# A change to a kernel

A Trainium2 kernel in Tile for eight cores. Each change is traced through the code before it is run; then its result is given, and at the end why.

## The inputs

From the reference program:

~~~python
D_MODEL = 1024
BATCH = 1
SEQ = 256
DEPTH = 1
CHUNK = 64
MIX_W = D_MODEL
POOL_W = MIX_W // 2
CONV_W = MIX_W - POOL_W
POOL_WINDOWS = (2, 4, 8, 16)
N_POOL_GROUPS = len(POOL_WINDOWS)
POOL_GROUP_W = POOL_W // N_POOL_GROUPS
N_CONV_GROUPS = 4
CONV_K = 3
IN_PROJ_W = POOL_W + 3 * CONV_W
MEM_LEN = 256
N_XHEADS = 4
XHEAD_DIM = D_MODEL // N_XHEADS
N_EXPERTS = 32
TOP_K = 4
D_FF = D_MODEL
SWIGLU_LIMIT = 7.0
SWIGLU_ALPHA = 1.702
EXPERT_BLOCK = 256
RMS_EPS = 1e-5
kernel_name = "hybrid_pool_conv_xattn_moe_encoder"
_drawn_inputs = setup_float32
def setup_float32(seed: int = 0) -> dict:
    key = jax.random.key(0)
    ks = jax.random.split(key, 24)
    f32 = jnp.float32
    nrm = lambda k, shape, scale: jax.random.normal(k, shape, f32) * scale
    gain = lambda k, shape: 1.0 + 0.05 * jax.random.normal(k, shape, f32)
    L = DEPTH
    return {
        "x": jax.random.normal(ks[0], (BATCH, SEQ, D_MODEL), f32),
        "mem": jax.random.normal(ks[1], (BATCH, MEM_LEN, D_MODEL), f32),
        "g_mix": gain(ks[2], (L, D_MODEL)),
        "w_in": nrm(ks[3], (L, D_MODEL, IN_PROJ_W), D_MODEL ** -0.5),
        "w_pool": nrm(ks[4], (L, N_POOL_GROUPS, POOL_GROUP_W, POOL_GROUP_W), POOL_GROUP_W ** -0.5),
        "pool_scale": 1.0 + 0.1 * jax.random.normal(ks[5], (L, POOL_W), f32),
        "conv_w": nrm(ks[6], (L, CONV_K, CONV_W), CONV_K ** -0.5),
        "w_out": nrm(ks[7], (L, MIX_W, D_MODEL), MIX_W ** -0.5),
        "g_xattn": gain(ks[8], (L, D_MODEL)),
        "g_mem": gain(ks[9], (L, D_MODEL)),
        "w_q": nrm(ks[10], (L, D_MODEL, D_MODEL), D_MODEL ** -0.5),
        "w_k": nrm(ks[11], (L, D_MODEL, D_MODEL), D_MODEL ** -0.5),
        "w_v": nrm(ks[12], (L, D_MODEL, D_MODEL), D_MODEL ** -0.5),
        "w_o": nrm(ks[13], (L, D_MODEL, D_MODEL), D_MODEL ** -0.5),
        "g_moe": gain(ks[14], (L, D_MODEL)),
        "w_router": nrm(ks[15], (L, D_MODEL, N_EXPERTS), D_MODEL ** -0.5),
        "b_router": nrm(ks[16], (L, N_EXPERTS), 0.01),
        "w_gate_up": nrm(ks[17], (L, N_EXPERTS, D_MODEL, 2 * D_FF), D_MODEL ** -0.5),
        "b_gate_up": nrm(ks[18], (L, N_EXPERTS, 2 * D_FF), 0.01),
        "w_down": nrm(ks[19], (L, N_EXPERTS, D_FF, D_MODEL), D_FF ** -0.5),
        "b_down": nrm(ks[20], (L, N_EXPERTS, D_MODEL), 0.01),
        "g_final": gain(ks[21], (D_MODEL,)),
    }
def setup_float32(seed=0):
    import zlib
    import numpy as np
    out = dict(_drawn_inputs(seed))
    spreads = {}
    factors = {'g_xattn': 3.219,
     'g_mem': 4.112,
     'b_gate_up': 35.745,
     'b_down': 40.721,
     'g_moe': 2.812,
     'b_router': 7.214}
    for name, (base, spread) in spreads.items():
        noise = np.random.default_rng([zlib.crc32(name.encode()), seed]).standard_normal(out[name].shape)
        drawn = base * np.exp(spread * noise) if base else spread * noise
        out[name] = __import__('jax').numpy.asarray(drawn.astype(out[name].dtype))
    for name, factor in factors.items():
        out[name] = (out[name] * factor).astype(out[name].dtype)
    return out
def setup_inputs():
    return {k: jnp.asarray(v).astype(jnp.bfloat16) for k, v in setup_float32(0).items()}
~~~

## The kernel

This version passes the check below. Parts that the changes do not touch are left out, as marked.

~~~python
from contextlib import ExitStack
import concourse.bass as bass
import concourse.tile as tile
from concourse import mybir
from concourse.replica_groups import get_hbm_peer
BF = mybir.dt.bfloat16
F16 = mybir.dt.float16
F32 = mybir.dt.float32
I32 = mybir.dt.int32
I8 = mybir.dt.int8
I16 = mybir.dt.int16
ALU = mybir.AluOpType
ACTF = mybir.ActivationFunctionType
AX = mybir.AxisListType
ET = mybir.EngineType
EPS = 1e-5
CAP = 64
OV = CAP
U1, U2 = 2.0 ** -16, 2.0 ** -14
DEPTH = 4
RING = 28
PIECES = ((0, 512), (512, 768), (768, 1024))
OUTS = tuple((c, c + 256) for c in range(0, 1024, 256))
# ... lines 24 to 39 left out
def kernel(tc, ins, outs):
    nc = tc.nc
    out = outs[0]
    PE, DVE, ACT, POOL, SP = nc.tensor, nc.vector, nc.scalar, nc.gpsimd, nc.sync
    pid_sp = SP.partition_id()
    pid_v = DVE.partition_id()
    groups = [list(range(8))]
    def bc(ap, dim, n):
        a = ap.unsqueeze(dim)
        shape = list(a.shape)
        shape[dim] = n
        return a.broadcast_to(shape)
# ... lines 52 to 58 left out
    ):
        def big(shape=(128, 512), dt=F32, name="big"):
            return ps.tile(list(shape), dt, name=name, tag="big", bufs=2)
        def res(shape=(128, 512), dt=F32, name="res"):
            return ps.tile(list(shape), dt, name=name, tag="res", bufs=2)
        def misc(shape=(128, 512), dt=F32, name="misc"):
            return ps.tile(list(shape), dt, name=name, tag="misc", bufs=2)
        def gu(shape=(128, 512), dt=F32, name="gu"):
            return ps.tile(list(shape), dt, name=name, tag="gu", bufs=2)
        def slot():
            return ring.tile([128, 2048], BF, name="w")
        rowi = kp.tile([128, 256], F32, name="rowi")
        coli = kp.tile([128, 1], F32, name="coli")
        pi = kp.tile([128, 1], I32, name="pi")
        veca = kp.tile([32, 128], BF, name="veca")
        vecb = kp.tile([64, 128], BF, name="vecb")
        wtab = kp.tile([128, 8], F32, name="wtab")
        negh = kp.tile([128, 2], F32, name="negh")
        DVE.memset(veca[:], 0.0)
        DVE.memset(vecb[:], 0.0)
        x = slot()[:].rearrange("p (a d) -> p a d", a=2)
        for tt in range(2):
            ACT.dma_start(out=x[:, tt, :], in_=ins["x"][0, tt * 128:(tt + 1) * 128, :])
        ACT.dma_start(out=vecb[32:33, :], in_=ins["pool_scale"][0:1, :])
        ACT.dma_start(out=vecb[33:36, 0:64], in_=ins["conv_w"][0])
        POOL.iota(rowi[:], [[1, 256]], base=0, channel_multiplier=0, allow_small_or_imprecise_dtypes=True)
        POOL.iota(coli[:], [[1, 1]], base=0, channel_multiplier=1, allow_small_or_imprecise_dtypes=True)
        POOL.iota(pi[:], [[1, 1]], base=0, channel_multiplier=1)
        for i in range(4):
            POOL.memset(wtab[:, 2 * i:2 * i + 2], float(2 ** (i + 1)))
        wi = slot()[:].rearrange("p (k n) -> p k n", k=8)
        w_in_v = ins["w_in"][0].rearrange("(k p) (s n) -> p k s n", p=128, s=4)
        for k2 in range(4):
            ks = slice(k2 * 2, k2 * 2 + 2)
            for kk in range(2):
                SP.dma_start(out=wi[:, k2 * 2 + kk, :].rearrange("p (s n) -> p s n", s=4),
                             in_=w_in_v[:, k2 * 2 + kk, :, bass.ds(pid_sp * 64, 64)])
        wpl = kp.tile([128, 128], BF, name="wpl")
        POOL.dma_start(out=veca[0:8, :], in_=ins["g_mix"][0].rearrange("(r c) -> r c", c=128))
        POOL.dma_start(out=wpl[0:64, :], in_=ins["w_pool"][0, 0])
        mem = slot()[:].rearrange("p (a d) -> p a d", a=2)
        for tt in range(2):
            POOL.dma_start(out=mem[:, tt, :], in_=ins["mem"][0, tt * 128:(tt + 1) * 128, :])
        gmm = kp.tile([128, 8], BF, name="gmm")
        POOL.dma_start(out=gmm[:], in_=ins["g_mem"][0].rearrange("(p k) -> p k", k=8))
        POOL.dma_start(out=vecb[24:32, :], in_=ins["g_moe"][0].rearrange("(r c) -> r c", c=128))
        wkv = slot()[:].rearrange("p (a k n) -> p a k n", a=2, k=8)
        wkk, wvv = wkv[:, 0, :, :], wkv[:, 1, :, :]
        SP.dma_start(out=wkk, in_=ins["w_k"][0].rearrange("(p k) n -> p k n", k=8))
        wo2 = slot()
        wop, woc = wo2[:, 0:1024], wo2[:, 1024:2048]
        SP.dma_start(out=wop, in_=ins["w_out"][0, bass.ds((pid_sp // 2) * 128, 128), :])
        SP.dma_start(out=woc[0:64, :], in_=ins["w_out"][0, bass.ds(pid_sp * 64 + 512, 64), :])
        SP.dma_start(out=wvv, in_=ins["w_v"][0].rearrange("(p k) n -> p k n", k=8))
        wqq = slot()[:].rearrange("p (k n) -> p k n", k=8)
        SP.dma_start(out=wqq, in_=ins["w_q"][0].rearrange("(k p) n -> p k n", p=128))
        woo = slot()[:].rearrange("p (k n) -> p k n", k=2)
        SP.dma_start(out=woo, in_=ins["w_o"][0].rearrange("(k p) n -> p k n", p=128))
        gxa = kp.tile([128, 1024], BF, name="gxa")
        grow = kp.tile([33, 1024], BF, name="grow")
        POOL.dma_start(out=grow[0:1, :], in_=ins["g_xattn"][0:1, :])
        wr = kp.tile([128, 8, 32], BF, name="wr")
        gmr = kp.tile([128, 8], BF, name="gmr")
        POOL.dma_start(out=wr[:], in_=ins["w_router"][0].rearrange("(p k) n -> p k n", k=8))
        POOL.dma_start(out=gmr[:], in_=ins["g_moe"][0].rearrange("(p k) -> p k", k=8))
        brt = kp.tile([32, 32], BF, name="brt")
        POOL.dma_start(out=brt[:], in_=bc(ins["b_router"][0, :], 0, 32))
        bgu = kp.tile([128, 2048], BF, name="bgu")
        res_r = kp.tile([64, 1024], BF, name="res_r")
        res_l = kp.tile([64, 32], BF, name="res_l")
        gfin = kp.tile([32, 1024], BF, name="gfin")
        POOL.dma_start(out=grow[32:33, :], in_=ins["g_final"][:].unsqueeze(0))
        T1 = kp.tile([128, 8, 2, 256], BF, name="T1")
        T2 = kp.tile([128, 8, 2, 256], BF, name="T2")
        pb_ = kp.tile([128, 4096], I16, name="partb")[:].bitcast(BF)
        rb_ = kp.tile([128, 4096], I16, name="recvb")[:].bitcast(BF)
        ab_ = kp.tile([128, 2112], I16, name="gathb")[:].bitcast(BF)
        kv = kp.tile([128, 1536], I16, name="kv")
        kvb, kvh = kv[:].bitcast(BF), kv[:].bitcast(F16)
        kT = kvb.rearrange("p (s c) -> p s c", s=2)[:, :, 0:512].rearrange("p s (b m) -> p s b m", b=2)
        vv = kvh.rearrange("p (s c) -> p s c", s=2)[:, :, 512:768].rearrange("p s (a d) -> p s a d", a=2)
        part1 = pb_[:, 0:3072].rearrange("p (a d) -> p a d", a=2)
        recv1 = rb_[:, 0:3072].rearrange("p (a d) -> p a d", a=2)
        hn2a = ab_[:, 0:1536]
        part3 = pb_[:, 0:1024].bitcast(F16)
        recv3 = rb_[:, 0:1024].bitcast(F16)
        part5 = [pb_[:, 2 * a:2 * b].rearrange("p (a d) -> p a d", a=2) for a, b in PIECES]
        recv5 = [rb_[:, 2 * a:2 * b].rearrange("p (a d) -> p a d", a=2) for a, b in PIECES]
# ... lines 147 to 150 left out
        hn2r = kp.tile([128, 2048], I16, name="hn2r")[:].bitcast(BF)
        outs_ = hn2r[0:32, 0:1024]
        hn3s = hn2r[0:32, 0:1056]
        ident = kp.tile([128, 128], BF, name="ident")
        identf = kp.tile([128, 128], F32, name="identf")
        identh = kp.tile([128, 128], F16, name="identh")
        band = kp.tile([128, 2, 256], BF, name="band")
        inv = kp.tile([128, 256], F32, name="inv")
        pidf = kp.tile([128, 1], F32, name="pidf")
        winf = kp.tile([128, 1], F32, name="winf")
        gTa = kp.tile([128, 32], F32, name="gTa")
        gT = kp.tile([128, 64], F32, name="gT")
        sel = kp.tile([128, 2, 128], BF, name="sel")
        selx = kp.tile([128, 2, 128], BF, name="selx")
        sel3 = kp.tile([128, 128], BF, name="sel3")
        tri = kp.tile([128, 128], BF, name="tri")
        ones = kp.tile([128, 128], BF, name="ones")
        onef = kp.tile([128, 128], F32, name="onef")
        esel = kp.tile([128, 4, CAP], BF, name="esel")
        wrf = kp.tile([128, 8, 32], F32, name="wrf")
        brf = kp.tile([32, 32], F32, name="brf")
        zero = kp.tile([128, 32], BF, name="zero")
        DVE.memset(zero[:], 0.0)
        DVE.memset(ones[:], 1.0)
        DVE.memset(negh[:], -0.5)
        DVE.tensor_scalar(ident[:], rowi[:, 0:128], coli[:, 0:1], None, ALU.is_equal)
        DVE.tensor_copy(identf[:], ident[:])
        p16 = wk.tile([128, 2], I32, name="p16")
        pm16 = wk.tile([128, 2], F32, name="pm16")
        pxo = wk.tile([128, 1], F32, name="pxo")
        def sel_columns(m, c):
            for t in range(2):
                o = m[:, t, :].rearrange("p (g a t) -> p g a t", a=2, t=16)[:, :, t, :]
                DVE.tensor_scalar(o, bc(rowi[:, 0:16], 1, 4), c, None, ALU.is_equal)
        DVE.tensor_single_scalar(p16[:, 0:1], pi[:], 15, ALU.bitwise_and)
        DVE.tensor_single_scalar(p16[:, 1:2], pi[:], 31, ALU.bitwise_and)
        DVE.tensor_copy(pm16[:], p16[:])
        POOL.memset(sel[:], 0.0)
        POOL.memset(selx[:], 0.0)
        DVE.tensor_scalar(sel3[:].rearrange("p (g t) -> p g t", t=32), bc(rowi[:, 0:32], 1, 4), pm16[:, 1:2], None, ALU.is_equal)
        DVE.tensor_copy(identh[:], ident[:])
        DVE.tensor_copy(pidf[:], rowi[:, bass.ds(pid_v, 1)])
        DVE.tensor_copy(winf[:], wtab[:, bass.ds(pid_v, 1)])
        cnt = wk.tile([128, 256], F32, name="cnt", tag="kb", bufs=10)
        DVE.tensor_scalar(cnt[:, 0:128], rowi[:, 0:128], 1.0, winf[:, 0:1], ALU.add, ALU.min)
        dd = wk.tile([128, 256], F32, name="dd", tag="kb", bufs=10)
        m2 = wk.tile([128, 256], F32, name="m2", tag="kb", bufs=10)
# ... lines 198 to 200 left out
        m1 = wk.tile([128, 128], F32, name="m1", tag="kb", bufs=10)
        DVE.memset(band[:, 0, 144:256], 0.0)
        DVE.tensor_copy(band[:, 0, 128:144], m2[:, 128:144])
        def row_square(src, ss, tt):
            jk = wk.tile([128, 1024], BF, name="jk")
            ACT.activation(jk[:], src[:, tt, :], ACTF.Square, accum_out=ss[:, tt:tt + 1])
        def rows_finish(ss, name):
            ms = wk.tile([128, 2], F32, name=name + "_ms")
            POOL.tensor_scalar(ms[:], ss[:], 1.0 / 1024, EPS, ALU.mult, ALU.add)
            r = wk.tile([128, 2], F32, name=name + "_r")
            POOL.tensor_tensor(r[:], ms[:], negh[:], ALU.pow)
            return r
        def raw_transpose(src, cols=lambda row, kt: row[:, kt * 128:(kt + 1) * 128]):
            pts = [(big, misc)[h % 2]((128, 2, 256), BF, name="pt") for h in range(4)]
            for kt in range(8):
                for tt in range(2):
                    PE.transpose(pts[kt % 4][:, kt // 4, tt * 128:(tt + 1) * 128], cols(src[:, tt, :], kt), ident[:])
            return pts
        def gained(pts, gain, dst):
            for kt in range(8):
                p = pts[kt % 4][:, kt // 4, :]
                g = gain[:, kt:kt + 1]
                ACT.activation(dst[:, kt, 0, :], p, ACTF.Copy, scale=g)
                DVE.scalar_tensor_tensor(dst[:, kt, 1, :], p, g, dst[:, kt, 0, :], ALU.mult, ALU.subtract)
        def warm(n, f=misc, into=None):
            src = T1[:, 7:8, :, :].rearrange("p a h t -> p (a h t)")
            if into is None:
                pw = f(name="pwarm")
                for _ in range(n):
                    PE.matmul(pw[:], ident[:], src, start=True, stop=True)
            else:
                for _ in range(n):
                    PE.matmul(into, zero[:], src, start=False, stop=False, skip_group_check=True)
        DVE.scalar_tensor_tensor(m1[:], dd[:, 0:128], 0.0, cnt[:, 0:128], ALU.is_equal, ALU.mult)
        DVE.tensor_tensor(band[:, 0, 0:128], m2[:, 0:128], m1[:], ALU.subtract)
        cc = stack.enter_context(tc.collective(replica_groups=groups, sems=14, shared_outs=[rb_, ab_, kv[:]]))
        def warm_early(n):
            pw = gu(name="pwarm")
            for _ in range(n):
                PE.matmul(pw[:, 0:128], ident[:], ident[:], start=True, stop=True)
        warm_early(18)
        xpt = raw_transpose(x)
# ... lines 243 to 246 left out
        xss = wk.tile([128, 2], F32, name="x_ss")
# ... lines 248 to 252 left out
        DVE.tensor_scalar(inv[:, 16:256], rowi[:, 16:256], 0.0, inv[:, 15:16], ALU.mult, ALU.add)
        gained(xpt, gTa, T1[:])
        rx = rows_finish(xss, "x")
        pin = [gu((128, 256), name="pin") for _ in range(2)]
        for kt in range(8):
            for hl in range(2):
                for tt in range(2):
                    PE.matmul(pin[tt][:], T1[:, kt, hl, tt * 128:(tt + 1) * 128], wi[:, kt, :],
                              start=kt == 0 and hl == 0, stop=kt == 7 and hl == 1)
        pvb = misc((128, 64), BF, name="pvb")
        PE.transpose(pvb[:], vecb[:], ident[0:64, 0:64])
        POOL.tensor_copy(wpl[64:128, :], wpl[0:64, :])
        POOL.tensor_copy(woc[64:128, :], woc[0:64, :])
        uu = wk.tile([128, 2, 2, 64], BF, name="u")
        zg = wk.tile([128, 2, 128], F32, name="zg", tag="kb", bufs=10)
        gcs = wk.tile([128, 2, 64], F32, name="gcs")
# ... lines 269 to 278 left out
        warm(4, big)
        pd = misc((64, 256), name="pd")
        for hl in range(2):
            PE.matmul(pd[:], uu[:, 0, hl, :], band[:, 0, :], start=hl == 0, stop=False)
# ... lines 283 to 287 left out
        d2 = wk.tile([128, 256], BF, name="d2")
        ACT.copy(d2[0:64, :], pd[:])
        DVE.tensor_tensor(d2[64:128, :], pd[:], d2[0:64, :], ALU.subtract)
        pp = misc((128, 256), name="pp")
        PE.matmul(pp[:], wpl[:], d2[:], start=True, stop=True)
        warm(4, gu)
        zc = wk.tile([64, 256], F32, name="zc", tag="kb", bufs=10)
        ACT.activation(zc[:], pz[0:64, :], ACTF.Copy, scale=gT[0:64, 35:36])
        gbT = wk.tile([64, 256], F32, name="gbT", tag="kb", bufs=10)
        ACT.copy(gbT[:], pz[64:128, :])
        ypf = wk.tile([128, 256], F32, name="ypf", tag="kb", bufs=10)
        yp = wk.tile([128, 2, 256], BF, name="yp", tag="kb", bufs=10)
        DVE.scalar_tensor_tensor(ypf[:], pp[:], gT[:, 32:33], inv[:], ALU.mult, ALU.mult)
        ACT.copy(yp[:, 0, :], ypf[:])
        mss = wk.tile([128, 2], F32, name="m_ss")
        row_square(mem, mss, 0)
        DVE.scalar_tensor_tensor(zc[:, 1:256], pz[0:64, 0:255], gT[0:64, 34:35], zc[:, 1:256], ALU.mult, ALU.add)
        DVE.scalar_tensor_tensor(zc[:, 2:256], pz[0:64, 0:254], gT[0:64, 33:34], zc[:, 2:256], ALU.mult, ALU.add)
        DVE.tensor_tensor(yp[:, 1, :], ypf[:], yp[:, 0, :], ALU.subtract)
        DVE.tensor_tensor(zc[:], zc[:], gbT[:], ALU.mult)
        yc = wk.tile([128, 256], BF, name="yc")
        ACT.copy(yc[0:64, :], zc[:])
        row_square(mem, mss, 1)
        DVE.tensor_tensor(yc[64:128, :], zc[:], yc[0:64, :], ALU.subtract)
        DVE.tensor_scalar(gT[:, 24:32], gT[:, 24:32], 32.0, None, ALU.mult)
        DVE.scalar_tensor_tensor(pxo[:], pidf[:], -16.0, coli[:], ALU.mult, ALU.add)
        sel_columns(selx, pxo[:, 0:1])
        sel_columns(sel, pm16[:, 0:1])
        pbs = []
        for tt in range(2):
            ts_ = slice(tt * 128, (tt + 1) * 128)
            for h in range(2):
                pb = (big, gu)[tt](name="pb")
                hs = slice(h * 512, (h + 1) * 512)
                PE.matmul(pb[:], yp[:, 0, ts_], wop[:, hs], start=True, stop=False)
                PE.matmul(pb[:], yp[:, 1, ts_], wop[:, hs], start=False, stop=False)
                pbs.append((pb, ts_, hs))
        for pb, ts_, hs in pbs:
            PE.matmul(pb[:], yc[:, ts_], woc[:, hs], start=False, stop=True)
        gmf = kp.tile([128, 8], F32, name="gmf")
        POOL.tensor_copy(gmf[:], gmm[:])
        rm = rows_finish(mss, "m")
        for i, (pb, ts_, hs) in enumerate(pbs):
            tt, h = i // 2, i % 2
            hi = part1[:, tt, h * 512:(h + 1) * 512].bitcast(F16)
            ACT.copy(hi, pb[:])
            lo = wk.tile([128, 512], BF, name="lo", tag="kb", bufs=10)
            DVE.tensor_tensor(lo[:], pb[:], hi, ALU.subtract)
            POOL.tensor_scalar(part1[:, tt, 1024 + h * 256:1024 + (h + 1) * 256].bitcast(I8), lo[:], 1 / U1, 0.0, ALU.mult, ALU.add)
        for h in range(2):
            pgx = misc(name="pgx")
            PE.matmul(pgx[:], ones[0:1, :], grow[0:1, h * 512:(h + 1) * 512], start=True, stop=True)
            ACT.activation(gxa[:, h * 512:(h + 1) * 512], pgx[:], ACTF.Copy, scale=32.0)
        hist = []
        def load_chunk(e, i):
            t = slot()
            for a in (range(2) if (e, i) != (3, 11) else range(3)):
                o = t[:, (a % 2) * 1024:(a % 2 + 1) * 1024]
                if i < 8:
                    src = ins["w_gate_up"][0, e, i * 128:(i + 1) * 128, a * 1024:(a + 1) * 1024]
                elif e < 3:
                    src = ins["w_down"][0, e, (i - 8) * 256 + a * 128:(i - 8) * 256 + (a + 1) * 128, :]
                elif i < 10:
                    r = (i - 8) * 512 + a * 256
                    src = ins["w_down"][0, e, r:r + 256, 0:512].rearrange("(k p) d -> p k d", p=128)
                    o = o.rearrange("p (k d) -> p k d", k=2)
                else:
                    c = 512 + (i - 10) * 256
                    k0, k1 = ((0, 4), (4, 8))[a] if i == 10 else ((0, 4), (4, 6), (6, 8))[a]
                    src = ins["w_down"][0, e, k0 * 128:k1 * 128, c:c + 256].rearrange("(k p) d -> p k d", p=128)
                    o = t[:, k0 * 256:k1 * 256].rearrange("p (k d) -> p k d", k=k1 - k0)
                d = SP.dma_start(out=o, in_=src)
                if len(hist) >= DEPTH:
                    tc.add_manual_dep(d.ins, hist[-DEPTH].ins.name,
# ... lines 362 to 365 left out
        A2A = "R (S t) a d -> S (R t) a d"
        AG = "R (a t) d -> S (R t) a d"
        if True:
            s1, s2, s3, s4, s5, s6, s7, s8, s9, s10, s11, s12, s13, s14 = cc.sems
            def a2a(dst, src, sem, pat=A2A, buf=None):
                n = cc.remote_dma_broadcast_einops(dst, src, remote_sem=sem, rearrange=pat, sizes={"t": 16})
                cc.wait_inc(sem, n, acquire=[rb_ if buf is None else buf])
            def ag(dst, src, sem):
                n = cc.remote_dma_broadcast_einops(dst, src, remote_sem=sem, repeat=AG, sizes={"t": 16})
                cc.wait_inc(sem, n, acquire=[dst])
            a2a(recv1.bitcast(I16), part1.bitcast(I16), s1)
            POOL.memset(onef[:], 1.0)
            pr = [res(name="pr") for _ in range(2)]
            for h in range(2):
                for tt in range(2):
                    PE.matmul(pr[h][:], selx[:, tt, :], x[:, tt, h * 512:(h + 1) * 512], start=tt == 0, stop=False,
                              skip_group_check=True)
            mpt = raw_transpose(mem, lambda row, kt: row.rearrange("t (p k) -> t k p", k=8)[:, kt, :])
            dgs = []
            for tt in range(2):
                dg = wk.tile([128, 128], F32, name="dg", bufs=2)
                DVE.tensor_scalar(dg[:], identf[:], rm[:, tt:tt + 1], None, ALU.mult)
                dgs.append(dg)
            gained(mpt, gmf, T2[:])
            pk = gu((128, 256), name="pk")
            for i in range(16):
                kt, hl = i // 2, i % 2
                PE.matmul(pk[:], wkk[:, kt, :], T2[:, kt, hl, :], start=i == 0, stop=i == 15)
            pvs = [big((128, 128), name="pvv") for _ in range(2)]
            def rows_square(pr, n, name):
                ss = [wk.tile([128, 1], F32, name=name + "_ss%d" % h) for h in range(2)]
                for h in range(2):
                    jk = wk.tile([128, 512], BF, name="jkq", tag="kb", bufs=10)
                    ACT.activation(jk[0:n, :], pr[h][0:n, :], ACTF.Square, accum_out=ss[h][0:n, :])
                ms = wk.tile([128, 1], F32, name=name + "_ms")
                DVE.tensor_scalar(ms[0:n, :], ss[0][0:n, :], ss[1][0:n, 0:1], 1024 * EPS, ALU.add, ALU.add)
                r = wk.tile([128, 1], F32, name=name + "_r")
                POOL.tensor_tensor(r[0:n, :], ms[0:n, :], negh[0:n, 0:1], ALU.pow)
                return r
            warm(2)
            los = {}
            for h in range(2):
                for tt in range(2):
                    lo = los[h, tt] = wk.tile([128, 512], BF, name="lo", tag="kb", bufs=10)
                    DVE.tensor_scalar(lo[:], recv1[:, tt, 1024 + h * 256:1024 + (h + 1) * 256].bitcast(I8),
                                      U1, None, ALU.mult)
            for hl in range(2):
                for h in range(2):
                    for tt in range(2):
                        r = los[h, tt][:] if hl else recv1[:, tt, h * 512:(h + 1) * 512].bitcast(F16)
                        PE.matmul(pr[h][:], sel[:, tt, :], r, start=False, stop=hl == 1 and tt == 1, skip_group_check=True)
            prb = misc((128, 256), name="prb")
            for tt in range(2):
                PE.matmul(prb[:, tt * 128:(tt + 1) * 128], onef[:], dgs[tt][:], start=True, stop=True)
            for mt in range(2):
                for i in range(16):
                    kt, hl = i // 2, i % 2
                    PE.matmul(pvs[mt][:], T2[:, kt, hl, mt * 128:(mt + 1) * 128], wvv[:, kt, :], start=i == 0, stop=i == 15)
            warm(16, gu)
            r1 = rows_square(pr, 128, "h1")
            hgt = wk.tile([128, 2, 512], F32, name="hg")
# ... lines 427 to 431 left out
            for h in range(2):
                hs = slice(h * 512, (h + 1) * 512)
                lo = wk.tile([128, 512], BF, name="lo", tag="kb", bufs=10)
# ... lines 435 to 438 left out
            rmb = wk.tile([128, 256], F32, name="rmb", tag="kb", bufs=10)
            DVE.tensor_copy(rmb[:], prb[:])
            kf = wk.tile([128, 256], F32, name="kf", tag="kb", bufs=10)
# ... lines 442 to 454 left out
            qT = kp.tile([128, 2, 2, 128], BF, name="qT")
            hT = [T1[:, 4 * i:4 * i + 4, :, :].rearrange("p k h t -> p (k h t)")[:, 0:1024].bitcast(dt).rearrange("p (k t) -> p k t", k=8)
                  for i, dt in enumerate((F16, BF))]
            los = []
            for h in range(2):
                lo = wk.tile([128, 512], BF, name="lo", tag="kb", bufs=10)
# ... lines 461 to 463 left out
            for hl in range(2):
                for h in range(2):
                    pt = (big, misc)[h]((128, 4, 128), (F16, BF)[hl], name="ptq")
                    for k4 in range(4):
                        c = slice(k4 * 128, (k4 + 1) * 128)
# ... lines 469 to 484 left out
            terms = [(dt_, a, b) for a, b in ((0, 0), (0, 1), (1, 0)) for dt_ in range(2)]
            for i, (dt_, a, b) in enumerate(terms):
                PE.matmul(psc[:], qT[:, dt_, a, :], kT[:, dt_, b, :], start=i == 0, stop=i == 5)
            warm(4, gu)
            nm = wk.tile([128, 1], F32, name="nm")
            sm = wk.tile([128, 1], F32, name="sm")
            rs = wk.tile([128, 1], F32, name="rs")
            DVE.tensor_reduce(nm[:], psc[:], AX.X, ALU.max, negate=True)
            pe_ = wk.tile([128, 256], F16, name="pe")
            ACT.activation(pe_[:], psc[:], ACTF.Exp, bias=nm[:, 0:1], accum_out=sm[:, 0:1])
            ppt = misc((128, 2, 128), F16, name="ppt")
            for mt in range(2):
                PE.transpose(ppt[:, mt, :], pe_[:, mt * 128:(mt + 1) * 128], identh[:])
            warm(1, gu)
            pT = kp.tile([128, 2, 128], F16, name="pT")
            DVE.tensor_copy(pT[:], ppt[:])
            DVE.reciprocal(rs[:], sm[:])
            po = misc((128, 2, 128), name="po")
            for dt_ in range(2):
                for mt in range(2):
                    PE.matmul(po[:, dt_, :], vv[:, dt_, mt, :], pT[:, mt, :], start=mt == 0, stop=mt == 1)
            warm(1, gu)
            oT = wk.tile([128, 2, 128], F16, name="oT")
            DVE.tensor_copy(oT[:, 0, :], po[:, 0, :])
            ACT.copy(oT[:, 1, :], po[:, 1, :])
            for h in range(2):
                pb = (big, gu)[h](name="pb3")
                for kt in range(2):
                    PE.matmul(pb[:], oT[:, kt, :], woo[:, kt, h * 512:(h + 1) * 512], start=kt == 0, stop=kt == 1)
                o = part3[:, h * 512:(h + 1) * 512]
                if h == 0:
                    DVE.tensor_scalar(o, pb[:], rs[:, 0:1], None, ALU.mult)
                else:
                    ACT.activation(o, pb[:], ACTF.Copy, scale=rs[:, 0:1])
            a2a(recv3, part3, s3, "R (S t) d -> S (R t) d")
            POOL.tensor_scalar(tri[:], rowi[:, 0:128], coli[:, 0:1], None, ALU.is_gt)
            POOL.tensor_scalar(wrf[:], wr[:], 32.0, None, ALU.mult)
            POOL.tensor_tensor(wrf[:], wrf[:], bc(gmr[:], 2, 32), ALU.mult)
            POOL.tensor_copy(brf[:], brt[:])
            POOL.memset(bgu[:], 0.0)
            POOL.dma_start(out=bgu[0:4, :], in_=ins["b_gate_up"][0])
            bdn = grow[0:4, :]
            POOL.dma_start(out=bdn, in_=ins["b_down"][0])
            for h in range(2):
                pgf = misc(name="pgf")
                PE.matmul(pgf[:], ones[32:33, :], grow[32:33, h * 512:(h + 1) * 512], start=True, stop=True)
                DVE.tensor_scalar(gfin[:, h * 512:(h + 1) * 512], pgf[0:32, :], 32.0, None, ALU.mult)
            for e in range(4):
                DVE.tensor_scalar(esel[:, e, :], rowi[:, 0:CAP], 0.0, coli[:, 0:1], ALU.mult, ALU.add)
                DVE.tensor_scalar(esel[:, e, :], esel[:, e, :], float(e), None, ALU.is_equal)
            def bias_gate_up(e, pgu):
                for o, dst in zip((0, 1024), pgu):
                    for ft in range(8):
                        PE.matmul(dst[:, ft * CAP:(ft + 1) * CAP], bgu[:, o + ft * 128:o + (ft + 1) * 128], esel[:, e, :],
                                  start=ft == 0, stop=False, skip_group_check=True)
            warm(4, big)
            for h in range(2):
                PE.matmul(pr[h][:], sel3[:], recv3[:, h * 512:(h + 1) * 512], start=False, stop=True, skip_group_check=True)
            h2 = wk.tile([32, 1024], F32, name="h2")
            DVE.tensor_copy(h2[:, 0:512], pr[0][0:32, :])
            ACT.copy(h2[:, 512:1024], pr[1][0:32, :])
            warm(2, big)
            p3 = misc((128, 8, 32), name="p3")
            for kt in range(8):
                PE.transpose(p3[:, kt, :], h2[:].rearrange("t (p k) -> t k p", k=8)[:, kt, :], identf[0:32, 0:32])
# ... lines 550 to 552 left out
            warm(1, big)
            pl = misc((32, 32), name="pl")
            for kt in range(8):
                PE.matmul(pl[:], h3T[:, kt, :], wrf[:, kt, :], start=kt == 0, stop=kt == 7)
            ACT.activation(hn3s[:, 0:1024], h2[:], ACTF.Copy, scale=r2[:, 0:1])
            warm(2, big)
# ... lines 559 to 561 left out
            lg = wk.tile([32, 32], F32, name="lg")
            DVE.scalar_tensor_tensor(lg[:], pl[:], r2[:, 0:1], brf[:], ALU.mult, ALU.add)
            m8 = wk.tile([32, 8], F32, name="m8")
            DVE.max(m8[:], lg[:])
            nm0 = wk.tile([32, 1], F32, name="nm0")
            DVE.tensor_scalar(nm0[:], m8[:, 0:1], -1.0, None, ALU.mult)
            ex = wk.tile([32, 32], F32, name="ex")
            ACT.activation(ex[:], lg[:], ACTF.Exp, bias=nm0[:, 0:1])
            em = wk.tile([32, 32], F32, name="em")
            es = wk.tile([32, 1], F32, name="es")
            DVE.scalar_tensor_tensor(em[:], lg[:], m8[:, 3:4], ex[:], ALU.is_ge, ALU.mult, accum_out=es[:])
            er = wk.tile([32, 1], F32, name="er")
# ... lines 574 to 578 left out
            POOL.tensor_tensor(res_r[32:64, :], h2[:], res_r[0:32, :], ALU.subtract)
            extra = T2[:].rearrange("p k h t -> p (k h t)")[:, 2048:4096].rearrange("p (a d) -> p a d", a=2)
            myg = wk.tile([128, 2, 4], F32, name="myg")
            DVE.tensor_copy(myg[:], hn3a[:, :, bass.ds(pid_v * 4 + 1024, 4)])
            msk = wk.tile([128, 2, 4], BF, name="msk")
            DVE.tensor_scalar(msk[:], myg[:], 0.0, None, ALU.is_gt)
            warm(2, big)
            ppos = misc((128, 2, 4), name="ppos")
            PE.matmul(ppos[:, 0, :], tri[:], msk[:, 0, :], start=True, stop=True)
            PE.matmul(ppos[:, 1, :], ones[:], msk[:, 0, :], start=True, stop=False)
            PE.matmul(ppos[:, 1, :], tri[:], msk[:, 1, :], start=False, stop=True)
            warm(2, big)
            pos = wk.tile([128, 2, 4], F32, name="pos")
            DVE.tensor_scalar(pos[:], msk[:], -1024.0, 1024.0, ALU.mult, ALU.add)
            DVE.tensor_tensor(pos[:], pos[:], ppos[:], ALU.add)
            mska = wk.tile([128, 2, 32], BF, name="mska")
            mxf = wk.tile([128, 1], F32, name="mxf")
            mxi = wk.tile([128, 1], I32, name="mxi")
            P = wk.tile([128, 2, 4, CAP], BF, name="P", tag="kb", bufs=10)
            for tt in range(2):
                DVE.tensor_tensor(P[:, tt, :, :], bc(rowi[:, 0:CAP], 1, 4),
                                  bc(pos[:, tt, :], 2, CAP), ALU.is_equal)
            xg = T2[:].rearrange("p k h t -> p (k h t)")[:, 0:2048].rearrange("p (k e c) -> p k e c", k=8, e=4)
            for k2 in range(4):
                px = (big, misc)[k2 % 2]((128, 2, 4 * CAP), name="px")
                for kk in range(2):
                    kt = k2 * 2 + kk
# ... lines 606 to 617 left out
            GT = kp.tile([128, 4, 2, 128], BF, name="GT")[:]
            pG = misc((128, 4, 2, 128), BF, name="pG")
            Pgs = []
            for tt in range(2):
                Pg = wk.tile([128, 4, 2, CAP], BF, name="Pg", tag="kb", bufs=10)
                for dup in range(2):
                    DVE.tensor_tensor(Pg[:, :, dup, :], P[:, tt, :, :], bc(myg[:, tt, :], 2, CAP), ALU.mult)
                Pgs.append(Pg)
            mygb = wk.tile([128, 2, 4], BF, name="mygb")
            DVE.tensor_copy(mygb[:], myg[:])
            gl4 = kp.tile([4, 2, 128], BF, name="gl4")
            def gate_transposes():
                pgt = big((4, 2, 128), BF, name="pgt")
                for tt in range(2):
                    PE.transpose(pgt[:, tt, :], mygb[:, tt, :], ident[:])
                ACT.copy(gl4[:], pgt[:])
                for tt in range(2):
                    for e in range(4):
                        PE.transpose(pG[:, e, tt, :], Pgs[tt][:, e, :, :].rearrange("p a c -> p (a c)"), ident[:])
                DVE.tensor_copy(GT, pG[:])
# ... lines 638 to 642 left out
            def overflow(e):
# ... lines 644 to 650 left out
                G2 = wk.tile([hn, 2, 2, 128], BF, name="G2", tag="kb", bufs=10)
# ... lines 652 to 659 left out
                for b in range(2):
                    for tt in range(2):
                        p = misc((hn, 128), BF, name="pG2")
                        PE.transpose(p[:], Pg2[:, tt, b * hn:(b + 1) * hn], ident[:])
                        DVE.tensor_copy(G2[:, b, tt, :], p[:])
                for ft in range(8):
                    blk = wsc.rearrange("p (s k n) -> p s k n", s=2, k=8)
                    ps2 = []
                    for s_ in range(2):
                        c = s_ * 1024 + ft * 128
                        POOL.dma_start(out=blk[:, s_, :, :],
                                      in_=ins["w_gate_up"][0, e, :, c:c + 128].rearrange("(k p) n -> p k n", p=128))
                    for s_ in range(2):
                        c = s_ * 1024 + ft * 128
                        p = big((128, n), name="pgu2")
                        PE.matmul(p[:], bgu[:, c:c + 128], esel[:, e, 0:1].broadcast_to([128, n]), start=True, stop=False)
                        for kt in range(8):
                            PE.matmul(p[:], blk[:, s_, kt, :], xg2[:, kt, :], start=False, stop=kt == 7)
# ... lines 678 to 682 left out
                for dh in range(2):
                    ds_ = slice(dh * 512, (dh + 1) * 512)
                    py2 = [misc(name="py2") for _ in range(2)]
                    for r in range(2):
                        wd = wsc.rearrange("p (k d) -> p k d", k=4)
                        POOL.dma_start(out=wd, in_=ins["w_down"][0, e, r * 512:(r + 1) * 512, ds_].rearrange("(k p) d -> p k d", p=128))
                        for k4 in range(4):
                            ft = r * 4 + k4
# ... lines 691 to 693 left out
                    for b in range(2):
                        y = wk.tile([hn, 512], BF, name="ys2", tag="kb", bufs=10)
# ... lines 696 to 702 left out
            def gate_up(e):
# ... lines 704 to 709 left out
                for kt in range(8):
                    for o, dst in ((0, pg), (1024, pu)):
                        for ft in range(8):
                            PE.matmul(dst[:, ft * CAP:(ft + 1) * CAP], w[kt][:, o + ft * 128:o + (ft + 1) * 128],
                                      xg[:, kt, e, :], start=False, stop=kt == 7, skip_group_check=True)
                if e == 3:
                    warm(4)
                av = act[e] = wk.tile([128, 8, CAP], BF, name="av", tag="kb", bufs=10)
# ... lines 718 to 725 left out
            def banked(ap, dh):
                return ap.rearrange("p (h b n) -> p h b n", h=2, b=2)[:, :, dh, :]
            def down(e):
                w, av = wts[e], act[e]
                py = misc((128, 512), name="py")
                for ft in range(8):
                    for dh in range(2):
# ... lines 733 to 735 left out
                ysb = wk.tile([128, 512], BF, name="ysb", tag="kb", bufs=10)
                DVE.tensor_scalar(ysb[:, 0:256], py[:, 0:256], 1 / 1.702, None, ALU.mult)
                ACT.activation(ysb[:, 256:512], py[:, 256:512], ACTF.Copy, scale=1 / 1.702)
                def combine():
                    if not acc:
                        acc.extend([f(name="acc") for _ in range(2)] for f in (res, big))
                    if e == 0:
                        for tt in range(2):
                            for dh in range(2):
                                PE.matmul(acc[tt][dh][:], gl4[:, tt, :], banked(bdn, dh),
                                          start=True, stop=False, skip_group_check=True)
                    for tt in range(2):
                        for dh in range(2):
                            PE.matmul(acc[tt][dh][:], GT[dh * 64:(dh + 1) * 64, e, tt, :], ysb[dh * 64:(dh + 1) * 64, :],
                                      start=False, stop=False, tile_position=(dh * 64, 0), skip_group_check=True)
                return combine
            ys3 = [wk.tile([128, 512], BF, name="ysb", tag="kb", bufs=10) for _ in PIECES]
            py3 = [None] * 3
            def last_down(i, fts):
                w, av = wts[3], act[3]
                a, b = PIECES[i]
                n = b - a
                if fts[0] == 0:
                    py3[i] = misc((128, 512), name="py")
                for ft in fts:
                    c = (ft % 2) * 64
                    rhs = w[9 + i][:, ft * 256:(ft + 1) * 256] if i else w[8 + ft // 4][:, (ft % 4) * 512:(ft % 4 + 1) * 512]
                    PE.matmul(py3[i][c:c + 64, 0:n], av[:, ft, :], rhs, start=ft < 2, stop=ft >= 6, tile_position=(0, c))
                if fts[-1] == 7:
                    ACT.activation(ys3[i][:, 0:n], py3[i][:, 0:n], ACTF.Copy, scale=1 / 1.702)
            def last_combine(i):
                a, b = PIECES[i]
                for dh in range(2) if i == 0 else (i - 1,):
                    c = slice(256 * (i > 0), 256 * (i > 0) + 256)
                    d = slice(dh * 256, dh * 256 + 256) if i == 0 else slice(0, 256)
                    for tt in range(2):
                        PE.matmul(acc[tt][dh][:, c], GT[:, 3, tt, :], ys3[i][:, d], start=False, stop=True, skip_group_check=True)
                    DVE.tensor_copy(part5[i][:, 0, d], acc[0][dh][:, c])
                    ACT.copy(part5[i][:, 1, d], acc[1][dh][:, c])
                return cc.remote_dma_broadcast_einops(recv5[i], part5[i], remote_sem=(s5, s7, s10)[i], rearrange=A2A,
                                                      sizes={"t": 16})
# ... lines 777 to 785 left out
            c2()
            pct = misc((128, 32), name="pct")
            DVE.tensor_scalar(mska[:], hn3a[:, :, 1024:1056], 0.0, None, ALU.is_gt)
            for tt in range(2):
                PE.matmul(pct[:], ones[:], mska[:, tt, :], start=tt == 0, stop=tt == 1)
            DVE.tensor_reduce(mxf[:], pct[:], AX.X, ALU.max)
            DVE.tensor_copy(mxi[:], mxf[:])
            gate_up(3)
            sqt = wk.tile([32, 1], F32, name="sqt")
            ACT.activation(sqt[:], onef[0:32, 0:1], ACTF.Sqrt)
            def residual(i):
                a, b = PIECES[i]
                PE.matmul(prf[i][0:32, 0:b - a], res_l[:], res_r[:, a:b], start=True, stop=False, skip_group_check=True)
            last_down(0, range(0, 4))
            warm(2, gu)
# ... lines 801 to 813 left out
            def final_norm(recv, waits, dst, sem):
                p = [prf[i][0:32, 0:b - a] for i, (a, b) in enumerate(PIECES)]
                g = [gfin[:, a:b] for a, b in PIECES]
                hg = [hgt[0:32, 0, :], hgt[0:32, 1, 0:256]]
                ss = [wk.tile([32, 1], F32, name="h3_ss%d" % i) for i in range(3)]
                sab = wk.tile([32, 1], F32, name="h3_sab")
                r3 = wk.tile([32, 1], F32, name="h3_r")
                for i in range(3):
                    if waits is not None:
                        cc.wait_inc((s5, s7, s10)[i], waits[i], acquire=[recv5[i]])
                    for tt in range(2):
                        PE.matmul(p[i], sel[:, tt, 0:32], recv(i, tt), start=False, stop=tt == 1, skip_group_check=True)
                    jk = wk.tile([128, 512], BF, name="jkq", tag="kb", bufs=10)
                    ACT.activation(jk[0:32, 0:p[i].shape[1]], p[i], ACTF.Square, accum_out=ss[i][:])
# ... lines 828 to 836 left out
                DVE.scalar_tensor_tensor(outs_[:, 768:1024], p[2], r3[:, 0:1], g[2], ALU.mult, ALU.mult)
                for h, (a, b) in enumerate(OUTS):
                    n = cc.remote_dma_broadcast_einops(dst[h], outs_[:, a:b], remote_sem=sem[h], repeat=AG, sizes={"t": 16})
                    if sem[0] is not sem[1]:
# ... lines 841 to 844 left out
            final_norm(lambda i, tt: recv5[i][:, tt, :], n5, fin, (s6, s11, s12, s13))
            for h, (a, b) in enumerate(OUTS):
                SP.dma_start(out=out_v[:, :, a:b], in_=fin[h])
            most = nc.values_load(mxi[0:1, 0:1], engines=(ET.PE, ET.DVE, ET.Activation, ET.Pool), min_val=0, max_val=256)
            with tc.If(most > OV, preferred_fallthrough_block=False):
                for h, (a, b) in enumerate(OUTS):
                    DVE.tensor_scalar(extra[:, :, a:b], fin[h], 0.0, 0.0, ALU.is_lt, ALU.mult)
                for e in range(4):
                    overflow(e)
                a2a(recv6, extra, s8)
                final_norm(lambda i, tt: recv6[:, tt, PIECES[i][0]:PIECES[i][1]], None, fin2, (s9,) * 4)
                for h, (a, b) in enumerate(OUTS):
                    POOL.dma_start(out=out_v[:, :, a:b], in_=fin2[h])
~~~

## The check

Each version is built for the chip and then run in the instruction-level simulator with its race detector on. The run must end, and the outputs must be finite and agree with the reference within bounds. A version can fail by a data race, a semaphore race, a deadlock, NaN or inf, wrong values, a read of memory that it has not written, or a refusal by the build. The simulator fills memory that was never written with NaN and refuses most reads of bytes that still belong to an earlier tile. Tile gives a tile its slot at its first write; tiles of one tag take their slots in the order in which the code first writes them, while other ready work may be reordered; a deadlock over slots is found when the kernel is built.

## Change 1, to the kernel above

~~~diff
--- before.py
+++ after.py
@@ -99,8 +99,8 @@
         mem = slot()[:].rearrange("p (a d) -> p a d", a=2)
         for tt in range(2):
             POOL.dma_start(out=mem[:, tt, :], in_=ins["mem"][0, tt * 128:(tt + 1) * 128, :])
-        gmm = kp.tile([128, 8], BF, name="gmm")
-        POOL.dma_start(out=gmm[:], in_=ins["g_mem"][0].rearrange("(p k) -> p k", k=8))
+        grow = kp.tile([97, 1024], BF, name="grow")
+        POOL.dma_start(out=grow[64:65, :], in_=ins["g_mem"][0:1, :])
         POOL.dma_start(out=vecb[24:32, :], in_=ins["g_moe"][0].rearrange("(r c) -> r c", c=128))
         wkv = slot()[:].rearrange("p (a k n) -> p a k n", a=2, k=8)
         wkk, wvv = wkv[:, 0, :, :], wkv[:, 1, :, :]
@@ -115,12 +115,10 @@
         woo = slot()[:].rearrange("p (k n) -> p k n", k=2)
         SP.dma_start(out=woo, in_=ins["w_o"][0].rearrange("(k p) n -> p k n", p=128))
         gxa = kp.tile([128, 1024], BF, name="gxa")
-        grow = kp.tile([33, 1024], BF, name="grow")
         POOL.dma_start(out=grow[0:1, :], in_=ins["g_xattn"][0:1, :])
         wr = kp.tile([128, 8, 32], BF, name="wr")
-        gmr = kp.tile([128, 8], BF, name="gmr")
         POOL.dma_start(out=wr[:], in_=ins["w_router"][0].rearrange("(p k) n -> p k n", k=8))
-        POOL.dma_start(out=gmr[:], in_=ins["g_moe"][0].rearrange("(p k) -> p k", k=8))
+        POOL.dma_start(out=grow[96:97, :], in_=ins["g_moe"][0:1, :])
         brt = kp.tile([32, 32], BF, name="brt")
         POOL.dma_start(out=brt[:], in_=bc(ins["b_router"][0, :], 0, 32))
         bgu = kp.tile([128, 2048], BF, name="bgu")
@@ -324,8 +322,6 @@
                 pbs.append((pb, ts_, hs))
         for pb, ts_, hs in pbs:
             PE.matmul(pb[:], yc[:, ts_], woc[:, hs], start=False, stop=True)
-        gmf = kp.tile([128, 8], F32, name="gmf")
-        POOL.tensor_copy(gmf[:], gmm[:])
         rm = rows_finish(mss, "m")
         for i, (pb, ts_, hs) in enumerate(pbs):
             tt, h = i // 2, i % 2
@@ -334,6 +330,13 @@
             lo = wk.tile([128, 512], BF, name="lo", tag="kb", bufs=10)
             DVE.tensor_tensor(lo[:], pb[:], hi, ALU.subtract)
             POOL.tensor_scalar(part1[:, tt, 1024 + h * 256:1024 + (h + 1) * 256].bitcast(I8), lo[:], 1 / U1, 0.0, ALU.mult, ALU.add)
+        gmf = kp.tile([128, 2, 8], F32, name="gmf")
+        pgv = misc((128, 2, 8), name="pgv")
+        for i, base in enumerate((64, 96)):
+            row = grow[base:base + 1, :].rearrange("o (p k) -> o k p", k=8)
+            for k in range(8):
+                PE.matmul(pgv[:, i, k:k + 1], row[:, k, :], ones[base:base + 1, 0:1], start=True, stop=True)
+        DVE.tensor_copy(gmf[:], pgv[:])
         for h in range(2):
             pgx = misc(name="pgx")
             PE.matmul(pgx[:], ones[0:1, :], grow[0:1, h * 512:(h + 1) * 512], start=True, stop=True)
@@ -386,7 +389,7 @@
                 dg = wk.tile([128, 128], F32, name="dg", bufs=2)
                 DVE.tensor_scalar(dg[:], identf[:], rm[:, tt:tt + 1], None, ALU.mult)
                 dgs.append(dg)
-            gained(mpt, gmf, T2[:])
+            gained(mpt, gmf[:, 0, :], T2[:])
             pk = gu((128, 256), name="pk")
             for i in range(16):
                 kt, hl = i // 2, i % 2
@@ -519,7 +522,7 @@
             a2a(recv3, part3, s3, "R (S t) d -> S (R t) d")
             POOL.tensor_scalar(tri[:], rowi[:, 0:128], coli[:, 0:1], None, ALU.is_gt)
             POOL.tensor_scalar(wrf[:], wr[:], 32.0, None, ALU.mult)
-            POOL.tensor_tensor(wrf[:], wrf[:], bc(gmr[:], 2, 32), ALU.mult)
+            POOL.tensor_tensor(wrf[:], wrf[:], bc(gmf[:, 1, :], 2, 32), ALU.mult)
             POOL.tensor_copy(brf[:], brt[:])
             POOL.memset(bgu[:], 0.0)
             POOL.dma_start(out=bgu[0:4, :], in_=ins["b_gate_up"][0])
~~~

### Trace

1. Hunks in order.
 - Hunk 1: `gmm` [128,8] and its DMA go. `grow` becomes [97,1024], declared earlier, and g_mem is loaded as one row into `grow[64:65, :]`.
 - Hunk 2: the old `grow` [33,1024] and `gmr` go. g_moe is loaded into `grow[96:97, :]`.
 - Hunk 3: the Pool copy `gmm` to `gmf` goes.
 - Hunk 4: `gmf` becomes [128,2,8] F32. A new PSUM tile `pgv`, tag misc, receives 16 matmuls, and a DVE copy takes it to `gmf`.
 - Hunk 5: `gained` for mem takes `gmf[:, 0, :]`.
 - Hunk 6: `wrf` is multiplied by `gmf[:, 1, :]`.

2. Who writes the rows of `grow`? Row 0 comes from g_xattn, row 32 from g_final, row 64 from g_mem and row 96 from g_moe. Each is one whole 1024-element DMA row. The new matmuls read only rows 64 and 96, so the unwritten partitions between them are not touched. Both DMAs stand in the code before the matmuls, and Tile derives the read-after-write waits.

3. Does the later reuse of `grow` disturb this? `bdn = grow[0:4, :]` is overwritten with b_down. Rows 0 to 3 are disjoint from 32, 64 and 96. The only earlier reader of row 0 is the `pgx` pair, and that write-after-read is tracked as before the change.

4. Is the layout the same? The old load was `"(p k) -> p k"`, so element p*8+k sits at [p,k]. The new row view is `"o (p k) -> o k p"`, and `row[:, k, :]` is [1,128] with elements k, k+8, ..., k+1016. As stationary operand with K=1 and M=128, against `ones[base:base + 1, 0:1]` of shape [1,1], the output is [128,1], matching `pgv[:, i, k:k + 1]`. For k=0, partition 5 gets element 40; for k=4, partition 5 gets 44; for k=7, partition 127 gets 1023. These are the old positions. A bf16 value times 1.0 into fp32 is exact, so no value changes.

5. Do the sixteen `start=True` matmuls wipe each other? `pgv` is 2*8*4 = 64 bytes per partition in one bank. The Trainium skill's PSUM page states that a starting matmul clears the has_written bits over the bank, not the data. Each output column is written once and never accumulated onto, so earlier columns keep their values.

6. Slots: `pgv` takes a misc slot (2 buffers) after `pp`, and the two `pgx` tiles follow. `pp` is read by the `ypf` instruction, issued earlier. `pgv` is released by the DVE copy, whose inputs depend on those matmuls and two early DMAs. The later `mpt` tiles come after the `pgx` reads. No cycle forms. `pbs` hold big and gu, not misc.

7. Readers of `gmf`: ACT and DVE take `gain[:, kt:kt+1]` of `gmf[:, 0, :]`, a [128,1] F32 SBUF operand. Pool takes `bc(gmf[:, 1, :], 2, 32)`, shape [128,8,32], against `wrf` [128,8,32]. Pool reads SBUF only, and the PSUM evacuation is on DVE. `gmr` and `gmm` have no remaining printed use. SBUF growth is nil: `grow` keeps 2 KiB per partition, two small tiles leave and `gmf` gains 32 bytes.

8. Are the operand starts legal? Both operands of each matmul start on the same partition: 64 for i=0, 96 for i=1. The Trainium skill's TensorE page allows row starts of 0, 32, 64 and 96, with the row tile following the operands' start partition. The printed matmuls elsewhere use starts of 0, 32 and 64, so 96 is new here. By that page it is legal, although an additional builder check on 96 cannot be read from the code.

9. What do two different row starts mean for the one PSUM tile? With K=1 the first eight matmuls occupy row tile 64 to 95 and the last eight row tile 96 to 127. All sixteen write 128 partitions of one bank, that of `pgv`. Around the boundary the queue holds:
 - number 7: i=0, k=7, rows from 64, column 7 of `pgv`;
 - number 8: i=1, k=0, rows from 96, column 8 of `pgv`.
 The row groups do not conflict, so the weights of number 8 can be pulled ahead and its matmul can run beside number 7. No instruction lies between them, and no semaphore separates two instructions of one engine here.

10. Does disjointness of columns 7 and 8 close it? The Trainium skill's PSUM page says that different row tiles cannot access one PSUM bank at the same time, that software must order them, and that two such writes of one tiling mode into one bank and quadrant raise a collision, or give silently wrong sums at one or two columns per matmul. Both matmuls write all four quadrants of the same bank. Matmuls starting and finishing in program order does not prevent overlap: row-packed matmuls are described as starting about 4 ns apart. Tile gives two TensorE instructions queue order only, which suffices except across row tiles. Nothing closes the question.

11. Do other places have the same shape? In `combine`, `GT[dh * 64:(dh + 1) * 64, ...]` uses row tiles 0 and 64, but `acc[tt][dh]` gives each dh its own tile. The two `gl4` matmuls into `acc[tt][1]` use low rows with K=4, and the rows-64 write has K=64, so they are not of one tiling mode. `pgx` (row 0) and `pgf` (row 32) each have their own tiles. In `py3`, the split is over column tiles. Only `pgv` puts two row tiles back to back into one bank.

12. Weighing: layout, values, slots and lifetimes hold. The fault is the unordered pair at the i=0 to i=1 boundary, two row tiles into the bank of `pgv`, present on any schedule keeping these matmuls adjacent. A refusal of start partition 96 at build time is the second possibility, and the check not modelling row-tile overlap is the way it could pass. The forecast is a PSUM bank conflict between the matmuls from partitions 64 and 96.

Verdict before the run: it fails with a data race (chance of passing: 36 in 100).

### Result

The version failed with a data race.

~~~text
concourse.bass_interp.WorkerRaceCondition: Worker process crashed during simulation: 1 (exit code 1), 2 (exit code 1), 3 (exit code 1), 4 (exit code 1), 5 (exit code 1), 6 (exit code 1), 7 (exit code 1), 8 (exit code 1)
Worker 1 raised bass_rust.PsumBankConflict: PSUM bank conflict (core 0): PE WRITE(pgv_449) and the earlier PE WRITE(pgv_449) both use PSUM bank 5, partitions 0-31, and nothing orders them: the earlier instruction is PE instruction #220 and engine PE is only synchronized with PE instructions through #180. PSUM collision: two Tensor Engine matmuls from different row tiles (stationary operands at SBUF partitions 64 and 96, tiling mode 32x128) write the same PSUM bank quadrant (partitions 0-127 and 0-127) without ordering. The PE array runs different row tiles of one tiling mode concurrently; on t [cut]
Prior Instruction I-457 :  PE Matmult out=[dt.float32@pgv_449_set+7:[[16, 128], [1, 1]]] in=[dt.bfloat16@ones_193_set+8192:[[128, 1], [1, 1]], dt.bfloat16@grow_148_set+65543:[[1024, 1], [8, 128]]] start_tensor_calc=True stop_tensor_calc=True tile_size=(32, 128) tile_position=(64, 0) ldweights=False  layer=timed_kernel
Current Instruction I-458 :  PE Matmult out=[dt.float32@pgv_449_set+8:[[16, 128], [1, 1]]] in=[dt.bfloat16@ones_193_set+12288:[[128, 1], [1, 1]], dt.bfloat16@grow_148_set+98304:[[1024, 1], [8, 128]]] start_tensor_calc=True stop_tensor_calc=True tile_size=(32, 128) tile_position=(96, 0) ldweights=False  layer=timed_kernel
Prior Instruction Traceback:
File "kernel.py", line 338, in kernel
PE.matmul(pgv[:, i, k:k + 1], row[:, k, :], ones[base:base + 1, 0:1], start=True, stop=True)
~~~

## Trying a fix

Steps 9 and 10 found this fault. Instructions I-457 and I-458 are their numbers 7 and 8: they write columns 7 and 8 of `pgv_449` in bank 5 from row tiles 64 and 96. The message is cut after "on t". For these gain matmuls, each row tile gets its own PSUM tile.

~~~diff
--- before.py
+++ after.py
@@ -332,10 +332,10 @@
             POOL.tensor_scalar(part1[:, tt, 1024 + h * 256:1024 + (h + 1) * 256].bitcast(I8), lo[:], 1 / U1, 0.0, ALU.mult, ALU.add)
         gmf = kp.tile([128, 2, 8], F32, name="gmf")
-        pgv = misc((128, 2, 8), name="pgv")
         for i, base in enumerate((64, 96)):
+            pgv = misc((128, 8), name="pgv")
             row = grow[base:base + 1, :].rearrange("o (p k) -> o k p", k=8)
             for k in range(8):
-                PE.matmul(pgv[:, i, k:k + 1], row[:, k, :], ones[base:base + 1, 0:1], start=True, stop=True)
-        DVE.tensor_copy(gmf[:], pgv[:])
+                PE.matmul(pgv[:, k:k + 1], row[:, k, :], ones[base:base + 1, 0:1], start=True, stop=True)
+            DVE.tensor_copy(gmf[:, i, :], pgv[:])
         for h in range(2):
             pgx = misc(name="pgx")
~~~

The two live `pgv` tiles take the two misc slots, hence two banks, or the second waits for the first's DVE copy. Each `pgx` tile from row tile 0 waits for the copy that frees its slot, so those pairs are ordered too. The misc tag keeps two buffers and gains one tile, and no slot cycle forms. A fault hidden behind the early stop, in the later use of `gmf`, is the remaining risk, and a small one. Chance of passing: 91 in 100.

The patched version passed the check.

The run confirms that one PSUM tile per row tile passes the check, start partition 96 included; the patched version was not run on a chip. The patch cures the fault and keeps both gain rows. It gives up only the single DVE copy of both gains, which becomes two. The printed lines show no other place to mend. Whether the two tiles sat in two banks or one waited for the other, the pass does not tell.

## Why change 1 failed

The rule is on the Trainium skill's PSUM page: matmuls of different row tiles of one tiling mode may not write one bank and quadrant at the same time, and software must order them. Tile leaves two TensorE instructions in queue order. Before the change both gains came by DMA into `gmm` and `gmr`, with no matmul. A chip could give wrong values too: the page reports silently wrong sums at one or two columns per matmul, and these write one each.

The trace in hindsight. The forecast of the trace was right, and steps 9 and 10 decided it.

Step 6 holds for the failing version: `pgv` is the next misc tile after `pp`, since `warm(4, gu)` and `pbs` between them use gu and big. The arithmetic of steps 4 and 5 holds as well: elements 40, 44 and 1023, and 2*8*4 = 64 bytes.

Step 11 claims "Only `pgv` puts two row tiles back to back into one bank" while lines of `down` and `overflow` are left out, so it rests partly on unseen code.

The result settles the doubt of step 8 over start partition 96: the build accepted it, and the patched version keeps that start.

To carry over. When a change feeds matmuls from stationary operands at different 32-partition starts, check that no two row tiles of one tiling mode write one bank and quadrant without an order between them: a PSUM tile for each row tile is the simple way, or a wait between the writes. Disjoint columns of one bank and TensorE queue order do not separate them.
